# A change to a kernel

A Trainium2 kernel in Tile. Each change is traced through the code before it is run; then its result is given, and at the end why.

## The inputs

From the reference program:

~~~python
D_MODEL = 1024
BATCH = 1
SEQ = 512
DEPTH = 1
D_MIX = D_MODEL
HEAD_DIM = 64
D_RWKV = D_MIX // 2
D_NSA = D_MIX - D_RWKV
RWKV_HEADS = D_RWKV // HEAD_DIM
NSA_Q_HEADS = D_NSA // HEAD_DIM
NSA_KV_HEADS = 2
NSA_GROUP = NSA_Q_HEADS // NSA_KV_HEADS
D_KV = NSA_KV_HEADS * HEAD_DIM
LORA_W = 64
LORA_A = 64
LORA_G = 128
RWKV_SIZES = (D_RWKV, D_RWKV, D_RWKV, LORA_W, LORA_A, LORA_G)
N_RWKV_COLS = sum(RWKV_SIZES)
CMP_BLOCK = 32
CMP_STRIDE = 16
CMP_HIDDEN = 256
SEL_BLOCK = 64
SEL_TOPK = 16
WINDOW = 512
Q_BLOCK = 128
NSA_SIZES = (D_NSA, D_KV, D_KV, D_KV, D_KV, D_KV, D_KV, 3 * NSA_Q_HEADS)
N_NSA_COLS = sum(NSA_SIZES)
N_IN = N_RWKV_COLS + N_NSA_COLS
D_FF = -(-8 * D_MODEL // (3 * 256)) * 256
NORM_EPS = 1e-6
GN_EPS = 64e-5
NEG = -1e30
BIG = 1e30
DEPTH_2 = 2
MEM_LEN = 256
CONV_CH = D_MODEL // 4
CONV_WIDTH = 31
CONV_PAD = (CONV_WIDTH - 1) // 2
DIFF_HEADS = 4
DIFF_W = D_MODEL // 2
DIFF_DV = DIFF_W // DIFF_HEADS
DIFF_DH = DIFF_DV // 2
MEM_HEADS = 4
def setup_inputs(seed=0):
    out = dict(first_inputs(seed))
    for name, value in second_inputs(seed + 1).items():
        if name != "x":
            out[name + "_2"] = value
    return out
def setup_inputs(seed=0):
    import zlib
    import numpy as np
    out = dict(_drawn_inputs(seed))
    spreads = {}
    factors = {'norm1_g': 2.976,
     'rwkv_k_k': 44.72,
     'rwkv_k_a': 5.858,
     'rwkv_lnx_w': 53.248,
     'rwkv_lnx_b': 22.342,
     'nsa_pe_k': 26.89,
     'norm2_g': 10.521,
     'conv_b_2': 8.0,
     'conv_ln_g_2': 34.886,
     'conv_ln_b_2': 30.26,
     'lambda_q2_2': 4.333,
     'diff_norm_g_2': 22.869,
     'nsa_pe_v': 4.393,
     'mem_2': 4.582,
     'w_mem_kv_2': 4.281,
     'b_out_2': 4.93}
    for name, (base, spread) in spreads.items():
        noise = np.random.default_rng([zlib.crc32(name.encode()), seed]).standard_normal(out[name].shape)
        drawn = base * np.exp(spread * noise) if base else spread * noise
        out[name] = __import__('jax').numpy.asarray(drawn.astype(out[name].dtype))
    for name, factor in factors.items():
        out[name] = (out[name] * factor).astype(out[name].dtype)
    return out
~~~

## The kernel

This version passes the check below. Parts that the changes do not touch are left out, as marked.

~~~python
import math
from contextlib import ExitStack
import concourse.bass as bass
import concourse.tile as tile
from concourse import mybir
from concourse._compat import with_exitstack
F32 = mybir.dt.float32
F32R = mybir.dt.float32r
AF = mybir.ActivationFunctionType
OP = mybir.AluOpType
AX = mybir.AxisListType
PSUM = bass.MemoryType.PSUM
DRAM = bass.MemoryType.DRAM
T = 512
D = 1024
NT = T // 128
# ... lines 17 to 20 left out
             (32, 28), (46, 29), (64, 30), (91, 31), (512, None)]
def consts():
    import numpy as np
    p, t = np.arange(128)[:, None], np.arange(128)[None]
    q, x, c = p % 64, np.arange(64)[None], np.arange(512)[None]
    end = 16 * np.arange(31)[None, None] + 31 - 128 * np.arange(NT)[None, :, None] - p[:, :, None]
    hot = np.zeros((32, 1024))
    for (o0, b), (o1, _) in zip(T5_STARTS[:-1], T5_STARTS[1:]):
        hot[b, o0 + 511:o1 + 511] = 8.0
    a = [np.eye(128),
         np.full((128, 32), -0.5),
         np.where((t >= p) & (t // 64 == p // 64), -math.exp(-0.5), 0.0),
# ... lines 33 to 39 stand in the diff
    return {"k_a": cat(a), "k_b": cat(b), "k_hot": hot.astype(np.float32)}
@with_exitstack
def tile_hybrid_blocks(ctx: ExitStack, tc: tile.TileContext, I, out):
    nc = tc.nc
    dve, act, pool = nc.vector, nc.scalar, nc.gpsimd
    P = {"pin": False, "pinsp": True, "lo": dve, "cut": 1}
    class engine:
        def __init__(self, eng, key):
            self.eng, self.key = eng, key
        def __getattr__(self, op):
            def call(*a, **k):
                i = getattr(self.eng, op)(*a, **k)
                if P[self.key]:
                    tc.keep_in_program_order(i)
                return i
            return call
    pe, sp = engine(nc.tensor, "pin"), engine(nc.sync, "pinsp")
    def scope(st, name, bufs=1, **kw):
        return st.enter_context(tc.tile_pool(name=name, bufs=bufs, reuse_waits="tile", **kw))
    const = ctx.enter_context(tc.tile_pool(name="const", bufs=1))
    small = ctx.enter_context(tc.tile_pool(name="small", bufs=8))
# ... lines 61 to 69 stand in the diff
    def open_weights(st, raw, bufs, **kw):
        P["w"] = scope(st, "w", bufs, **kw)
        P["raw"] = raw
    def open_acc(st):
        P["acc"] = scope(st, "acc", 2, space=PSUM)
        P["tags"] = ["acx", "acc"]
    def acc_tile():
        P["tags"].append(P["tags"].pop(0))
        return P["acc"].tile([128, 512], F32, name="acc", tag=P["tags"][0])
    def sm(n, name, bufs=8):
        return small.tile([128, n], F32, name=name, tag=f"s{n}", bufs=bufs)
    def x_tile(name, dtype=F32):
        return xp.tile([128, 4, T], dtype, name=name, tag="x")
# ... lines 83 to 86 left out
    def toks(tt):
        return slice(tt * 128, (tt + 1) * 128)
    def xsel(X):
        return lambda k, tt: xk(X, k, toks(tt))
    def cols_of(name, vecs, dst):
        n = sum(v.shape[0] // 128 for v in vecs)
        rows = small.tile([128, 128], F32, name=name + "_rows", tag="rows", bufs=1)
        col, r = [], 0
        for v in vecs:
            k = v.shape[0] // 128
            sp.dma_start(rows[r:r + k, :], v.rearrange("(k p) -> k p", p=128))
            col.append(slice(r, r + k))
            r += k
        ps = bank("ps_cols", "pt")
        pe.transpose(ps[:, :n], rows[:n, :], ident[:n, :n])
        cols = dst.tile([128, n], F32, name=name)
        dve.tensor_copy(cols, ps[:, :n])
        return [cols[:, c] for c in col]
    def bcast_row(t, v, q=pool, pin=False):
        n = v.shape[0]
        i = q.dma_start(t, bass.AP(tensor=v.tensor, offset=v.offset, ap=[[0, 128], [1, n]]))
        if pin:
            tc.keep_in_program_order(i)
    def split_w(srcs, a, b, by_col=True, raw=None):
        if raw is None:
            raw = P["w"].tile([128, a, b], F32, name="wraw", tag="wraw", bufs=P["raw"])
        for dst, src in srcs:
            sp.dma_start(raw if dst is None else raw[:, :, dst] if by_col else raw[dst], src)
        wh = P["w"].tile([128, a, b], F32R, name="wh", tag="wh")
        wl = P["w"].tile([128, a, b], F32R, name="wl", tag="wl")
        act.copy(wh, raw)
        n = P["cut"] if P["lo"] is pool else 1
        for i in range(n):
            c = slice(i * a // n, (i + 1) * a // n)
            P["lo"].tensor_sub(wl[:, c], raw[:, c], wh[:, c].bitcast(F32))
# ... lines 122 to 126 left out
    def w_cols(w, cols):
        srcs, o = [], 0
        for c0, n in cols:
            srcs.append((slice(o, o + n), w[:, c0:c0 + n].rearrange("(k p) n -> p k n", p=128)))
            o += n
        return split_w(srcs, 8, 128)
    def fm_part(ps, wt, X, t0, t1):
        wh, wl = wt
        for k in range(8):
            mm3(ps[:, t0:t1], wh[:, k, :], wl[:, k, :], *xk(X, k, slice(t0, t1)), k == 0, k == 7)
    def fm_steps(ps, wt, X):
        wh, wl = wt
        for k in range(8):
            mm3(ps, wh[:, k, :], wl[:, k, :], *xk(X, k, slice(0, T)), k == 0, k == 7)
            if k % 2:
                yield
    def gemm_fm(w, cols, X, ntok=T):
        wt = w_cols(w, cols)
# ... lines 145 to 147 left out
    def gemm_fm_lead(jobs, X, mid=None, lo=(pool,)):
        ts, keep = [], P["lo"]
        for i, (w, cols) in enumerate(jobs):
            P["lo"] = lo[i % len(lo)]
            ts.append((acc_tile(), w_cols(w, cols)))
        P["lo"] = keep
# ... lines 154 to 158 left out
        return [ps for ps, _ in ts]
    def gemm_tm(w, k0, kt, n0, xs, evac, tail=2, rows=None, order=None, mid=None):
        ps = [acc_tile() for _ in range(NT)]
        chunks = []
        for c in order or range(0, kt, 2):
            n = min(2, kt - c)
            if rows:
                src = rows(w, k0 + c, n, slice(n0, n0 + 512))
            else:
                r0 = (k0 + c) * 128
                src = [(None, w[r0:r0 + n * 128, n0:n0 + 512].rearrange("(k p) n -> p k n", p=128))]
            chunks.append((c, n, src))
# ... lines 171 to 181 left out
        P["pin"] = mid is not None
        for tt in range(NT):
# ... lines 184 to 188 left out
    def rsqrt(o, v, n):
        pool.tensor_tensor(o, v, mhalf[:, :n], op=OP.pow)
    def half_stats(st, t, nh):
        dve.bn_stats(st[:, 6 * nh:6 * nh + 6], t[:, nh * 512:nh * 512 + 512])
    def rms_rstd(st, eps):
        mv, v, r = sm(2, "mv"), sm(1, "v"), sm(1, "r")
        dve.bn_aggr(mv, st)
        dve.scalar_tensor_tensor(v, mv[:, 0:1], mv[:, 0:1], mv[:, 1:2], op0=OP.mult, op1=OP.add)
        dve.tensor_scalar(v, v, eps, None, op0=OP.add)
        rsqrt(r, v, 1)
        return r
    def ln_inplace(t, stats, g_bc, b_bc, eps, cut=1, done=None):
        mv, v, r = sm(2, "mv"), sm(1, "v"), sm(1, "r")
        dve.bn_aggr(mv, stats)
        dve.tensor_scalar(v, mv[:, 1:2], eps, None, op0=OP.add)
        rsqrt(r, v, 1)
        for i in range(cut):
            c = slice(i * D // cut, (i + 1) * D // cut)
            dve.scalar_tensor_tensor(t[:, c], t[:, c], mv[:, 0:1], g_bc[:, c], op0=OP.subtract, op1=OP.mult)
            dve.scalar_tensor_tensor(t[:, c], t[:, c], r, b_bc[:, c], op0=OP.mult, op1=OP.add)
# ... lines 209 to 211 left out
    def to_feat(src, tt, X, a):
        TF.append(TF.pop(0))
        ps = bank("ps_t", TF[0], [128, 4, 128])
        for i in range(4):
            pe.transpose(ps[:, i, :], src[:, i * 128:(i + 1) * 128], ident)
        dh, dl = X[0][a][:, :, toks(tt)], X[1][a][:, :, toks(tt)]
        act.copy(dh, ps)
        dve.tensor_sub(dl, ps, dh.bitcast(F32))
    def stack_q(ps, e, q, bias=None):
        b, o = slice(64 * e, 64 * e + 64), slice(64 - 64 * e, 128 - 64 * e)
        if bias is None:
            act.copy(q[b], ps[b])
            dve.tensor_sub(q[o], ps[b], q[b].bitcast(F32))
        else:
            act.activation(q[b], ps[b], AF.Identity, bias=bias[b])
            dve.scalar_tensor_tensor(q[o], ps[b], bias[b], q[b].bitcast(F32), op0=OP.add, op1=OP.subtract)
    def stack_k(ps, e, kh, kl, bias=None):
        b = slice(64 * e, 64 * e + 64)
        for o in (slice(0, 64), slice(64, 128)):
            if bias is None:
                act.copy(kh[o], ps[b])
            else:
                act.activation(kh[o], ps[b], AF.Identity, bias=bias[b])
        for o in (slice(0, 64), slice(64, 128)):
            if bias is None:
                dve.tensor_sub(kl[o], ps[b], kh[b].bitcast(F32))
            else:
                dve.scalar_tensor_tensor(kl[o], ps[b], bias[b], kh[b].bitcast(F32), op0=OP.add, op1=OP.subtract)
# ... lines 240 to 249 left out
    tp = scope(stA, "mix1a", side="right")
    def tA(name, shape=None):
        return tp.tile(shape or [128, 512], F32, name=name, tag="t", bufs=8)
    def big(name, shape):
        return tp.tile(shape, F32, name=name, tag="big", bufs=5)
    misc = x_tile("misc")
    def on_all(name, v):
        t, row, one = big(name, [128, D]), misc[0:1, 0:2, :], misc[0:1, 2, 0:128]
        pool.memset(one, 1.0)
        sp.dma_start(row, v.rearrange("(o a n) -> o a n", o=1, a=2))
# ... lines 260 to 266 left out
    for tt in range(NT):
        t = big("xt", [128, D])
        sp.dma_start(t, x_in[toks(tt), :])
        xt.append(t)
        if tt == 0:
            sp.dma_start(ka, I["k_a"])
    X1 = new_x()
    junk = tA("junk", [128, 512])
    for tt in range(NT):
# ... lines 276 to 288 left out
        act.activation(dst, ps, AF.Copy, scale=omu[:, j:j + 1])
# ... lines 290 to 304 left out
        for tt in range(NT):
# ... lines 306 to 310 left out
        act.activation(k2, kf, AF.Square, scale=kkc[:, f:f + 1])
        act.activation(kr, kf, AF.Copy, scale=kkc[:, f:f + 1])
        sw, pw = tA("sw", [128, NT, 128]), bank("ps_w", "sc", [128, NT, 128])
        for tt in range(NT):
            pe.matmul(pw[:, tt, :], dwda[0:64, toks(tt)], w2s[0:64, f * 128:(f + 1) * 128], start=True, stop=True)
        dve.tensor_add(sw, pw, w0b[:, f * 128:(f + 1) * 128].unsqueeze(1).to_broadcast([128, NT, 128]))
        act.activation(sw, sw, AF.Tanh, scale=0.5)
# ... lines 318 to 327 left out
        act.activation(af, pa, AF.Tanh, bias=ha0[:, f:f + 1], scale=0.5)
# ... lines 329 to 333 left out
        for tt in range(NT):
# ... lines 335 to 337 left out
        act.activation(Ei, pl, AF.Exp, scale=-1.0)
        yield
        pi = bank("ps_i", "pt")
        for tt in range(NT):
# ... lines 342 to 375 left out
        for _ in range(3):
# ... lines 377 to 404 left out
        act.activation(sdg, sdg, AF.Tanh, scale=0.5)
        dve.tensor_scalar(sdg, sdg, 0.5, 0.5, op0=OP.mult, op1=OP.add)
    def compress(l8):
# ... lines 408 to 410 left out
        for nm in ("k", "v"):
            w1t.append(P["w"].tile([128, 4, 256], F32, name="w1t", tag="wraw", bufs=P["raw"]))
# ... lines 413 to 419 left out
    def vtk_steps():
        cols = [(slice(0, 128), nq + 896, 128), (slice(128, 280), nq + 1152, 152)]
# ... lines 422 to 430 left out
        for tt in range(NT):
# ... lines 432 to 472 left out
        for _ in range(n):
            if next(g, g) is g:
                return
    lead = gemm_fm_lead([(w_in, [(j * 128, 128)]) for j in (12, 4, 5, 6)], X1)
# ... lines 477 to 508 left out
        for _ in range((0, 0, 1, 3, 5, 9, 11, 12, 12).count(i)):
# ... lines 510 to 568 left out
    def q_load(n):
        raw, j, k4 = misc[:, n % 3, :].rearrange("p (k n) -> p k n", k=4), 1 + n // 2, n % 2 * 4
# ... lines 571 to 604 left out
    tp = scope(stC, "mix1c")
    RB = {"rg": 1, "rc": 1, "ry": 1, "ptb": 1}
    def tC(name, shape, bufs, tag=None, dtype=F32):
        return tp.tile(shape, dtype, name=name, tag=tag or name, bufs=bufs)
# ... lines 609 to 619 left out
    def nsa_compressed(j):
        bias, bc_ = tC("bias", [128, 2, T], 2), tC("bcmp", [128, NT, 2, 31], 1)
# ... lines 622 to 635 left out
        dve.tensor_reduce(m8, w, AX.X, OP.max, negate=True)
        on31 = lambda t: t.unsqueeze(3).to_broadcast([128, NT, 2, 31])
        dve.tensor_add(w, w, on31(m8))
        act.activation(w, w, AF.Exp, scale=0.125)
# ... lines 640 to 652 left out
    class nsa_unit:
        def __init__(u, j, qt, br, po):
            u.j, u.qt, u.br, u.po = j, qt, br, po
        def score(u):
            j, qt, br, n = u.j, u.qt, u.br, 128 * (u.qt + 1)
            bias = nsa[j][0]
# ... lines 659 to 762 left out
        py = rbank("ps_y", "ry", [128, 4, 64])
# ... lines 764 to 804 left out
    for c in range(8):
        tt, more = c // 2, c < 7
        seq.append((rwkv_rhs, c))
        if more:
            seq.append((rwkv_gram, c + 1, 0))
        seq.append((rwkv_solve, c))
# ... lines 811 to 813 left out
        if c % 2:
            if more:
                seq.append((rwkv_values, tt + 1))
            seq += [(rwkv_y, tt, 0), *last, (rwkv_y, tt, 1)]
        elif tt:
# ... lines 819 to 822 left out
    def q_steps(j):
        ps, ws = rbank("ps_q", "ry", [128, 512]), {}
        def split(k):
            wq = ws[k] = ws[k + 1] = tC("wq", [128, 2, 2, 128], 2, "yr", F32R)
            raw = raws[2 * j - 2 + k // 4][:, k % 4:k % 4 + 2]
            act.copy(wq[:, 0], raw)
            dve.tensor_sub(wq[:, 1], raw, wq[:, 0].bitcast(F32))
        split(0)
        for k in range(8):
# ... lines 832 to 834 left out
            mm3(ps, w[:, 0, k % 2, :], w[:, 1, k % 2, :], *xk(X1, k, slice(0, T)), k == 0, k == 7)
            if k % 4 == 3 and len(raws) < 6:
                raws.append(q_load(len(raws)))
# ... lines 838 to 844 left out
    def wout_rows(w, k, n, c):
        if k < 4:
            return [(slice(0, 128), w[k * 128:(k + n) * 128, c].rearrange("(k p) n -> p k n", p=128))]
        r = 512 + (k - 4) * 64
        return [(slice(64 * g, 64 * g + 64), w[r + 256 * g:r + 256 * g + 64 * n, c].rearrange("(k p) n -> p k n", p=64))
                for g in range(2)]
    def wout_split(c):
        raw = misc[:, 0:2, :]
        wts[c] = split_w(wout_rows(w_out, c, 2, slice(0, 512)), 2, 512, False, raw)
    def wo_part(c, tt):
# ... lines 855 to 858 left out
        for i in range(2):
            mm3(accs[tt], *xk(Y1, c + i, toks(tt)), wts[c][0][:, i, :], wts[c][1][:, i, :], c + i == 0, c + i == 7)
    def wo_steps():
        for tt in range(3):
# ... lines 863 to 865 left out
        for tt in range(3):
# ... lines 867 to 872 left out
    for j in range(4):
        po = []
        units += [nsa_unit(j, qt, br, po) for qt in QO for br in (1, 2)]
        comp.append(nsa_compressed(j))
    P["pin"] = True
    at, done = 0, 0
    def between(n=1):
# ... lines 880 to 882 left out
        if at == len(q_at) - 2:
            Y1[:] = new_x("y")
            g2s.append(tC("g2s", [128, 512], 1))
            sp.dma_start(g2s[0], I["rwkv_g2"][0])
# ... lines 887 to 892 left out
        if at in late:
# ... lines 894 to 899 left out
        if at in w_at:
            next(wgen)
    for _ in range(4):
        between()
    next(comp[0])
    for _ in range(4):
        between()
    next(comp[0])
    for i in range(34):
# ... lines 909 to 920 left out
        if i == 8:
            for h in range(4):
                sp.dma_start(skew[h], row[h:h + 1].to_broadcast([128, 1024]))
# ... lines 924 to 927 left out
    for tt in range(NT):
        pool.dma_start(y[tt], x_in[toks(tt), :])
    for _ in wgen:
# ... lines 931 to 934 left out
    cp = scope(ctx, "rows")
    def c4(name, shape=None, dtype=F32):
        return cp.tile(shape or [128, D], dtype, name=name, tag="c4", bufs=6)
    X2 = new_x()
    g2b = c4("g2b")
    bcast_row(g2b, I["norm2_g"][0])
    sts = [None] * NT
    def res_w1(nh):
        def f(tt, ps):
            h = y[tt]
            if nh == 0:
                sts[tt] = sm(12, "st")
            c = slice(nh * 512, nh * 512 + 512)
            dve.tensor_add(h[:, c], ps, h[:, c])
            half_stats(sts[tt], h, nh)
            if nh:
                r = rms_rstd(sts[tt], 1e-6)
                xn = c4("xn")
# ... lines 953 to 956 left out
    for tt in range(NT):
        wo_part(6, tt)
        res_w1(0)(tt, accs[tt])
    P["pin"] = False
# ... lines 961 to 965 left out
    def ffn(fp, up, w_down, parts, res, lead, pre=None, mid=None):
        j0 = 0
        for i, hk in enumerate(parts):
# ... lines 969 to 972 left out
            for j in range(j0, j0 + hk):
                hh, hl = (fp.tile([128, T], F32R, name=n, tag="hid", bufs=20) for n in ("hh", "hl"))
                h = up(j, lead.get(j))
                act.copy(hh, h)
                dve.tensor_sub(hl, h, hh.bitcast(F32))
                hid.append((hh, hl))
            def hsel(k, tt):
                return hid[k][0][:, toks(tt)], hid[k][1][:, toks(tt)]
# ... lines 981 to 986 left out
    lead = gemm_fm_lead([(w, [(j * 128, 128)]) for j in range(2) for w in (wg, wu)], X2, lo=(dve,))
    lead = {0: lead[0:2], 1: lead[2:4]}
    bc1 = [c4("bc") for _ in range(3)]
# ... lines 990 to 992 left out
    lay = []
    for l in range(2):
        lam0 = 0.8 - 0.6 * math.exp(-0.3 * l)
        cols = cols_of(
            f"c2{l}", [I[n + "_2"][l] for n in ("b_in", "conv_b", "conv_ln_g", "conv_ln_b")]
            + [I["conv_w_2"][l].rearrange("k c -> (k c)")], cp)
        half = [cp.tile([128, n], F32, name=f"half{n}{l}{i}") for i, n in enumerate((18, 2, 2))]
        for o, s in zip(half, (cols[0], cols[2], cols[3])):
            pool.tensor_scalar(o, s, 0.5, None, op0=OP.mult)
        lamt = c4("lamt", [128, 4, 64])
        for i, n in enumerate(("lambda_q1", "lambda_k1", "lambda_q2", "lambda_k2")):
            bcast_row(lamt[:, i, :], I[n + "_2"][l])
        ls = sm(2, "ls")
        for i in range(2):
            dve.tensor_tensor_reduce(lamt[:, 2 * i, :], lamt[:, 2 * i, :], lamt[:, 2 * i + 1, :], 1.0, 0.0,
                                     OP.mult, OP.add, ls[:, i:i + 1])
        act.activation(ls, ls, AF.Exp)
        nlam = cp.tile([128, 1], F32, name=f"nlam{l}")
        dve.scalar_tensor_tensor(nlam, ls[:, 1:2], -lam0, ls[:, 0:1], op0=OP.add, op1=OP.subtract)
# ... lines 1012 to 1018 stand in the diff
        act.activation(sg, pg, AF.Silu)
        dve.tensor_mul(sg, sg, pu)
        return sg
    def feats(tt, X):
        for a in range(2):
            to_feat(y[tt][:, 512 * a:512 * a + 512], tt, X, a)
    P["cut"] = 2
    def mid(tt, j):
        if (tt, j) in ((2, 3), (3, 2)):
            feats(tt - 2, nxt)
    def late_feats(X):
        return lambda i: feats(i + 1, X) if i in (1, 2) else None
    M = []
    def mem_feats():
        M[:] = [x_tile("mh", F32R), x_tile("ml", F32R)]
        M[:] = [m.rearrange("p a (b t) -> p (a b) t", b=2) for m in M]
        for mt in range(2):
            mr = c4("mr")
            pool.dma_start(mr, I["mem_2"][0][toks(mt), :])
            for a in range(2):
                TF.append(TF.pop(0))
                ps = bank("ps_t", TF[0], [128, 4, 128])
                for i in range(4):
                    pe.transpose(ps[:, i, :], mr[:, (4 * a + i) * 128:(4 * a + i + 1) * 128], ident)
                dh, dl = (m[:, 4 * a:4 * a + 4, toks(mt)] for m in M)
                act.copy(dh, ps)
                dve.tensor_sub(dl, ps, dh.bitcast(F32))
    def res1(i, last, nh):
        if last and nh:
            nxt[:] = new_x()
        def f(tt, ps):
            h = y[tt]
            c = slice(nh * 512, nh * 512 + 512)
            dve.tensor_add(h[:, c], ps, h[:, c])
            if last:
                if nh == 0:
                    sts[tt] = sm(12, "st"), sm(2, "sq")
# ... lines 1056 to 1059 left out
                if nh:
                    mv, v, r, s = sm(2, "mv"), sm(1, "v"), sm(1, "r"), sm(1, "s")
                    dve.tensor_add(v, sq[:, 0:1], sq[:, 1:2])
                    dve.tensor_scalar(v, v, 1.0 / D, 1e-6, op0=OP.mult, op1=OP.add)
                    dve.bn_aggr(mv, st)
                    dve.scalar_tensor_tensor(s, v, 1e-5, mv[:, 1:2], op0=OP.mult, op1=OP.add)
                    rsqrt(r, s, 1)
                    dve.scalar_tensor_tensor(h, h, mv[:, 0:1], bc1[1], op0=OP.subtract, op1=OP.mult)
                    dve.scalar_tensor_tensor(h, h, r, bc1[2], op0=OP.mult, op1=OP.add)
        return f
    with ExitStack() as st:
        fp = scope(st, "ffn1")
        ffn(fp, up1, I["ffn_w_down"][0], (8, 7, 7), res1, lead, mem_feats, mid)
    def res_ln(bc, scaled, last, nh, dst, pin=False):
        def f(tt, ps):
            h = y[tt]
            c = slice(nh * 512, nh * 512 + 512)
            if scaled:
                dve.scalar_tensor_tensor(h[:, c], h[:, c], ALPHA, ps, op0=OP.mult, op1=OP.add)
            else:
                i = dve.tensor_add(h[:, c], ps, h[:, c])
                if pin:
                    tc.keep_in_program_order(i)
            if last:
                if nh == 0:
                    sts[tt] = sm(12, "st")
                half_stats(sts[tt], h, nh)
                if nh:
                    ln_inplace(h, sts[tt], bc[0], bc[1], 1e-5, 2 if dst else 1, dst and (lambda c: dst(tt, c)))
        return f
    for l in range(2):
        X = list(nxt)
        stm = ExitStack()
# ... lines 1093 to 1133 stand in the diff
            wt = w_cols(wm, [(j * 128, 128)])
            ps = acc_tile()
            for k in range(8):
# ... lines 1137 to 1143 stand in the diff
            wh, wl = split_w([(None, wm[k4 * 128:(k4 + 4) * 128, 256:512]
                               .rearrange("(k p) n -> p k n", p=128))], 4, 256)
            for i in range(4):
                for mt in range(2):
                    mm3(pss[mt][:, 0:256], M[0][:, k4 + i, toks(mt)], M[1][:, k4 + i, toks(mt)], wh[:, i, :],
# ... lines 1149 to 1155 stand in the diff
        def v_steps():
            ps = [acc_tile() for _ in range(NT)]
            for c in range(0, 8, 2):
                wh, wl = split_w([(None, w_in2[c * 128:c * 128 + 256, 1536:2048]
                                   .rearrange("(k p) n -> p k n", p=128))], 2, 512)
                for tt in range(NT):
                    for k in range(2):
                        xh, xl = xk(X, c + k, toks(tt))
                        mm3(ps[tt], xh, xl, wh[:, k, :], wl[:, k, :], c + k == 0, c + k == 7)
                    if c == 6:
                        dve.tensor_add(vt2[:, tt, :], ps[tt], vb)
                    yield
        def head_proj(h, out):
# ... lines 1169 to 1171 left out
            for e in range(2):
                stack_k(ps, e, kt[:, 2 * e, :], kt[:, 2 * e + 1, :], bic[:, 8 + h:9 + h])
            ps, wt = acc_tile(), w_cols(w_in2, [((4 + h) * 128, 128)])
            yield from fm_steps(ps, wt, X)
            q = [lt("q", None, F32R, "q") for _ in range(2)]
            for e in range(2):
                stack_q(ps, e, q[e], bic[:, 4 + h:5 + h])
            W = c4("W", [128, 896])
# ... lines 1180 to 1182 left out
        def yk(k, s):
            return tuple(p[:, s] for p in ym[k])
        def feat_of(f, src, tag=None, dst=None):
            ps = tag("ps_t") if tag else bank("ps_t", "pt")
            for tt in range(NT):
                pe.transpose(ps[:, toks(tt)], src(tt), ident)
            if dst:
                ym[f] = [lt("ym", None, F32R, t) for t in dst]
            dh, dl = yk(f, slice(0, T))
            act.copy(dh, ps)
            dve.tensor_sub(dl, ps, dh.bitcast(F32))
        class unit:
            def __init__(u, h, qt, hd):
                u.h, u.qt, u.hd = h, qt, hd
            def score(u):
                q, kt, W = hp[u.h]
                qt, sums, es = u.qt, sm(2, "sums"), []
                for e in range(2):
                    ps = bank("ps_s", "sc")
                    scores(ps, q[e][:, toks(qt)], kt[:, 2 * e, :], kt[:, 2 * e + 1, :])
                    e_ = lt("e", tag="e")
                    nm = sm(1, "nm")
                    dve.tensor_tensor_reduce(e_, ps, W[:, 384 - 128 * qt:896 - 128 * qt], -0.125, 3e38,
                                             OP.add, OP.min, nm)
                    act.activation(e_, e_, AF.Exp, bias=nm, scale=-1.0, accum_out=sums[:, e:e + 1])
                    es.append(e_)
                rc, ra = sm(2, "rc"), sm(1, "ra")
                dve.reciprocal(rc, sums)
                dve.scalar_tensor_tensor(ra, rc[:, 1:2], nlam, sums[:, 0:1], op0=OP.mult, op1=OP.mult)
                dve.scalar_tensor_tensor(es[0], es[1], ra, es[0], op0=OP.mult, op1=OP.add)
                if qt == 0:
                    u.hd[:] = [None, sm(4, "f4"), sm(4, "ss4")]
# ... lines 1215 to 1217 left out
            def turn(u, e):
# ... lines 1219 to 1221 left out
                for k in range(NT):
                    pe.transpose(pt[:, k, :], u.e[:, toks(k)], ident)
                u.aT = lt("aT", [128, 4, 128], tag="aT")
                act.copy(u.aT, pt)
            def value(u):
# ... lines 1227 to 1230 left out
                for k in range(NT):
                    pe.matmul(u.po[:, qt, :], u.aT[:, k, :], vt2[:, k, h * 128:(h + 1) * 128],
                              start=k == 0, stop=k == NT - 1)
                jk = lt("jk", [128, 128], tag="jk")
                act.activation(jk, u.po[:, qt, :], AF.Square, accum_out=u.ss4[:, qt:qt + 1])
                if qt < NT - 1:
                    return
                v4, r4, f4 = sm(4, "v4"), sm(4, "r4"), u.f4
                dve.tensor_mul(v4, f4, f4)
                dve.tensor_mul(v4, v4, u.ss4)
                dve.tensor_scalar(v4, v4, 1.0 / 128, 1e-5, op0=OP.mult, op1=OP.add)
                rsqrt(r4, v4, 4)
                dve.tensor_mul(r4, r4, f4)
                for t in range(NT):
                    dve.scalar_tensor_tensor(mx[:, h, toks(t)], u.po[:, t, :], r4[:, t:t + 1], dng,
                                             op0=OP.mult, op1=OP.mult)
        class mem_unit:
            def __init__(u, qt):
                u.qt = qt
            def score(u):
                qt = u.qt
                u.sums = sm(4, "smem").rearrange("p (j e) -> p j e", e=2)
                u.prs, u.aT = [], []
                for e in range(2):
                    ps = bank("ps_s", "sc", [128, 2, 256])
                    for j in range(2):
                        scores(ps[:, j, :], qm[j][e][:, toks(qt)], mk[e][0][:, j, :], mk[e][1][:, j, :])
                    nm = sm(2, "nm2")
                    dve.tensor_reduce(nm, ps, AX.X, OP.max, negate=True)
                    dve.tensor_scalar(nm, nm, 0.125, None, op0=OP.mult)
                    pr = lt("pr", [128, 2, 256], tag="e")
                    for j in range(2):
                        act.activation(pr[:, j, :], ps[:, j, :], AF.Exp, bias=nm[:, j:j + 1], scale=0.125,
                                       accum_out=u.sums[:, j, e:e + 1])
                    u.prs.append(pr)
            def turn(u, e):
                pt = bank("ps_pt", "pt", [128, 2, 2, 128])
                for j in range(2):
                    for mt in range(2):
                        pe.transpose(pt[:, j, mt, :], u.prs[e][:, j, toks(mt)], ident)
                u.aT.append(lt("aT", [128, 2, 2, 128], tag="aT"))
                act.copy(u.aT[e], pt)
            def value(u):
                pm = bank("ps_pm", "po", [128, 2, 2, 64])
                for e in range(2):
                    for j in range(2):
                        c0 = (2 * j + e) * 64
                        for mt in range(2):
                            pe.matmul(pm[:, j, e, :], u.aT[e][:, j, mt, :], vm[:, mt, c0:c0 + 64],
                                      start=mt == 0, stop=mt == 1)
                rm = sm(4, "rm").rearrange("p (j e) -> p j e", e=2)
                dve.reciprocal(rm, u.sums)
                for j in range(2):
                    dve.tensor_mul(mm[j][:, u.qt, :].rearrange("p (e n) -> p e n", e=2), pm[:, j],
# ... lines 1285 to 1316 stand in the diff
            ps = gemm_fm(w_in2, [((16 + j) * 128, 128)], X)
            for e in range(2):
                stack_q(ps, e, qm[j][e], bic[:, 16 + j:17 + j])
        P["lo"] = dve
        hp = {}
        for _ in head_proj(0, hp):
            pass
        mm = [lt("mm", [128, NT, 128], tag="mm") for _ in range(2)]
        ym = {}
        bc = [c4("bc") for _ in range(2)]
        bcast_row(bc[0], I["ln1_g_2"][l])
        bcast_row(bc[1], I["ln1_b_2"][l])
        wo, accs = I["w_out_2"][l], {}
        def wo_part(nh, c, tts, ks):
# ... lines 1331 to 1335 left out
            for tt in tts:
                for k in ks:
                    first = (nh, tt) not in accs
                    if first:
                        P["tags"] = ["acc" if nh or tt < 2 else "acx"]
                        accs[nh, tt] = bank("acc", "sc") if nh and tt < 2 else acc_tile()
                    lh, ll = yk(k, toks(tt))
# ... lines 1343 to 1347 left out
        def fill_steps():
            yield from v_steps()
            P["tags"] = ["acc"]
            P["lo"] = pool
            for h in range(1, 4):
                for i, _ in enumerate(head_proj(h, hp)):
                    if h == 3 and i in (2, 5):
                        j = i // 3
                        feat_of(6 + j, lambda tt: mm[j][:, tt, :], xbank, ("mm", "mk"))
                    yield
            yield from wo_part(0, 6, (0,), (6, 7))
            Y = [x_tile("y", F32R) for _ in range(2)]
            for f in range(4):
                ym[2 + f] = [p[:, f, :] for p in Y]
            feat_of(2, lambda tt: mx[:, 0, toks(tt)], xbank)
# ... lines 1363 to 1365 left out
            feat_of(3, lambda tt: mx[:, 1, toks(tt)], xbank)
# ... lines 1367 to 1369 left out
            feat_of(4, lambda tt: mx[:, 2, toks(tt)])
# ... lines 1371 to 1375 left out
        def step(n):
            for _ in range(n):
                next(fill, None)
        units = [mem_unit(qt) for qt in range(NT)]
        for h in range(4):
            hd = []
            units += [unit(h, qt, hd) for qt in range(NT)]
        prev = late = None
        for i in range(22):
            u = units[i] if i < 20 else None
            if u:
                u.score()
# ... lines 1388 to 1403 stand in the diff
            if prev:
                prev.turn(1)
            step(1 if i < 4 else 0)
            if prev and i < 5:
                prev.value()
            if i == 12:
                bo = c4("bo")
                bcast_row(bo, I["b_out_2"][l], pin=True)
            if 14 <= i < 18:
                h = y[i - 14]
# ... lines 1414 to 1420 stand in the diff
        feat_of(5, lambda tt: mx[:, 3, toks(tt)])
        for _ in wo_part(1, 4, range(2), (4,)):
            pass
        X = new_x()
        evs = [res_ln(bc, False, True, nh, None, True) for nh in range(2)]
        for tt in range(NT):
            for nh in range(2 if tt < 2 else 1):
                for _ in wo_part(nh, 4, (tt,), (5,)):
                    pass
                evs[nh](tt, accs[nh, tt])
        for tt in (2, 3):
            for c in WO[::2]:
                for _ in wo_part(1, c, (tt,), (c, c + 1)):
# ... lines 1434 to 1437 left out
        P["tags"] = ["acx", "acc"]
        stm.close()
        wu2 = I["w_up_2"][l]
        lead = gemm_fm_lead([(wu2, [(j * 128, 128)]) for j in range(4)], X, late_feats(X))
        P["lo"] = dve
        P["pin"] = False
        bc = [c4("bc") for _ in range(2)]
        bcast_row(bc[0], I["ln2_g_2"][l])
        bcast_row(bc[1], I["ln2_b_2"][l])
        def up2(j, ld):
            ps = ld or gemm_fm(wu2, [(j * 128, 128)], X)
            h = fp.tile([128, T], F32, name="h2", tag="ft", bufs=3)
# ... lines 1450 to 1452 left out
        def store(tt, c):
            sp.dma_start(out[0][toks(tt), c], y[tt][:, c])
# ... lines 1455 to 1458 left out
        with ExitStack() as st:
            fp = scope(st, "ffn2")
            ffn(fp, up2, I["w_down_2"][l], (8, 8, 8, 8), res2, dict(enumerate(lead)),
# ... lines 1462 to 1469 left out
def kernel(**inputs):
# ... lines 1471 to 1481 left out
    out = nc.dram_tensor("out_0_dram", (1, T, D), F32, kind="ExternalOutput").ap()
# ... lines 1483 to 1486 left out
~~~

## The check

Each version is built for the chip and then run in the instruction-level simulator with its race detector on. The run must end, and the outputs must be finite and agree with the reference within bounds. A version can fail by a data race, a semaphore race, a deadlock, NaN or inf, wrong values, a read of memory that it has not written, or a refusal by the build. The simulator fills memory that was never written with NaN and refuses most reads of bytes that still belong to an earlier tile. Tile gives a tile its slot at its first write; tiles of one tag take their slots in the order in which the code first writes them, while other ready work may be reordered; a deadlock over slots is found when the kernel is built.

## Change 1, to the kernel above

~~~diff
--- before.py
+++ after.py
@@ -33,7 +33,8 @@
          p // 64 == np.arange(2)[None],
          np.concatenate([q < x, q <= x], 1),
          q < x,
-         p >= 31]
+         p >= 31,
+         p % 32 == np.arange(32)[None]]
     b = [np.where(c - 384 - p <= 0, c - 384 - p, -1e33),
          np.where(end <= 0, end, -1e33).reshape(128, -1)]
     cat = lambda v: np.concatenate([np.asarray(m, np.float32) for m in v], 1)
@@ -61,9 +62,10 @@
     wk = ctx.enter_context(tc.tile_pool(name="wk", bufs=1, space=PSUM))
     dram = ctx.enter_context(tc.tile_pool(name="dram", bufs=1, space=DRAM))
     xp = scope(ctx, "x", 8)
-    ka = const.tile([128, 483], F32, name="ka")
+    ka = const.tile([128, 515], F32, name="ka")
     ident, mhalf, tri, hones = ka[:, 0:128], ka[:, 128:160], ka[:, 160:288], ka[:, 288:290]
     gmask, nmask, gm = ka[:, 290:418], ka[:, 418:482], ka[:, 482:483]
+    quarter = ka[:, 483:515]
     PSB = {"sc": 2, "pt": 1, "po": 1}
     def bank(name, tag, shape=None):
         return wk.tile(shape or [128, 512], F32, name=name, tag=tag, bufs=PSB[tag])
@@ -1012,7 +1014,26 @@
         dng = cp.tile([128, 128], F32, name=f"dng{l}")
         bcast_row(dng, I["diff_norm_g_2"][l])
         pool.tensor_scalar(dng, dng, 1.0 - lam0, None, op0=OP.mult)
-        lay.append((*cols, *half, dng, nlam))
+        wpad = c4("wpad", [128, 2, 40])
+        pool.memset(wpad, 0.0)
+        pool.tensor_copy(wpad[:, :, 3:34], cols[4].rearrange("p (k f) -> p f k", f=2))
+        pool.tensor_copy(wpad[:, :, 39], cols[1])
+        wpd = dram.tile([256, 40], F32, name=f"wpd{l}")
+        sp.dma_start(wpd.rearrange("(f p) i -> p f i", f=2), wpad)
+        by_g = wpd.rearrange("(g c) i -> c g i", c=32)
+        wv, cbx = c4("wv", [128, 8, 36]), cp.tile([128, 8], F32, name=f"cbx{l}")
+        for q in range(4):
+            sp.dma_start(wv[32 * q:32 * q + 32], by_g[:, :, q:q + 36])
+            sp.dma_start(cbx[32 * q:32 * q + 32], by_g[:, :, 39])
+        taps = []
+        for i in range(9):
+            tp_ = c4("taps", [128, 32, 32])
+            w32 = wv.rearrange("p g m -> p (g m)")[:, 32 * i:32 * i + 32]
+            pool.tensor_mul(tp_, w32.unsqueeze(2).to_broadcast([128, 32, 32]),
+                            quarter.unsqueeze(1).to_broadcast([128, 32, 32]))
+            taps.append(dram.tile([128, 1024], F32, name=f"taps{l}{i}"))
+            sp.dma_start(taps[-1], tp_.rearrange("p a b -> p (a b)"))
+        lay.append((*cols, *half, dng, nlam, cbx, taps))
     def up1(j, ld):
         pg, pu = ld or (gemm_fm(wg, [(j * 128, 128)], X2), gemm_fm(wu, [(j * 128, 128)], X2))
         sg = fp.tile([128, T], F32, name="sg", tag="ft", bufs=3)
@@ -1093,41 +1114,27 @@
         m2 = scope(stm, "mix2")
         def lt(name, shape=None, dtype=F32, tag="l"):
             return m2.tile(shape or [128, T], dtype, name=name, tag=tag,
-                           bufs={"l": 3, "e": 5, "q": 4, "aT": 3, "mk": 5, "jk": 2, "cv": 2, "mm": 2}[tag])
-        bic, cbc, cgc, cbb, cwc, hb, hg, hbb, dng, nlam = lay[l]
+                           bufs={"l": 4, "e": 5, "q": 4, "aT": 2, "mk": 5, "jk": 1, "U": 1, "mm": 2}[tag])
+        bic, cbc, cgc, cbb, cwc, hb, hg, hbb, dng, nlam, cbx, taps = lay[l]
         w_in2 = I["w_in_2"][l]
         P["lo"] = pool
         lead = gemm_fm_lead([(w_in2, [(j * 128, 128)]) for j in (2, 0, 3, 1)], X, late_feats(X))
-        uc = [c4("uc", [128, T + 30]) for _ in range(2)]
+        ud = dram.tile([256, 4, 136], F32, name=f"ud{l}")
         for f in range(2):
-            pool.memset(uc[f][:, 0:15], 0.0)
-            pool.memset(uc[f][:, T + 15:T + 30], 0.0)
+            uc = c4("uc", [128, 4, 136])
+            pool.memset(uc, 0.0)
             sg = lt("sg")
             act.activation(sg, lead[2 * f], AF.Tanh, bias=hb[:, 2 + f:3 + f], scale=0.5)
             dve.tensor_scalar(sg, sg, 0.5, 0.5, op0=OP.mult, op1=OP.add)
-            dve.scalar_tensor_tensor(uc[f][:, 15:T + 15], lead[2 * f + 1], bic[:, f:f + 1], sg,
+            ps4, sg4 = (t.rearrange("p (a b) -> p a b", b=4) for t in (lead[2 * f + 1], sg))
+            dve.scalar_tensor_tensor(uc[:, 3, 3:131], ps4[:, :, 0], bic[:, f:f + 1], sg4[:, :, 0],
                                      op0=OP.add, op1=OP.mult)
-        cv = [lt("cv", tag="cv") for _ in range(2)]
-        def conv(f, k0, k1):
-            wc = cwc.rearrange("p (k f) -> p k f", f=2)[:, :, f]
-            for k in range(k0, k1):
-                u = uc[f][:, k:k + T]
-                if k == 0:
-                    (dve, pool)[f].tensor_scalar(cv[f], u, wc[:, 0:1], cbc[:, f:f + 1], op0=OP.mult, op1=OP.add)
-                elif f == 0:
-                    i = dve.scalar_tensor_tensor(cv[f], u, wc[:, k:k + 1], cv[f], op0=OP.mult, op1=OP.add)
-                    if k == k0:
-                        tc.keep_in_program_order(i)
-                else:
-                    m = lt("cm")
-                    i = act.mul(m, u, wc[:, k:k + 1])
-                    if k == k0:
-                        tc.keep_in_program_order(i)
-                    pool.tensor_add(cv[f], cv[f], m)
-        def conv2(k0, k1):
-            for f in range(2):
-                conv(f, k0, min(k1, 31))
-        conv2(0, 4)
+            dve.scalar_tensor_tensor(uc[:, 0:3, 4:132].rearrange("p q a -> p a q"), ps4[:, :, 1:4],
+                                     bic[:, f:f + 1], sg4[:, :, 1:4], op0=OP.add, op1=OP.mult)
+            sp.dma_start(ud[f * 128:f * 128 + 128], uc)
+        U = lt("U", [128, 8, 136], tag="U")
+        for q in range(4):
+            sp.dma_start(U[32 * q:32 * q + 32], ud.rearrange("(g c) q a -> q c g a", c=32)[q])
         wm = I["w_mem_kv_2"][l]
         mk = [[lt("mk", [128, 2, 256], F32R, "mk") for _ in range(2)] for e in range(2)]
         for j in range(2):
@@ -1137,7 +1144,6 @@
                 mm3(ps[:, 0:256], wt[0][:, k, :], wt[1][:, k, :], M[0][:, k, :], M[1][:, k, :], k == 0, k == 7)
             for e in range(2):
                 stack_k(ps[:, 0:256], e, mk[e][0][:, j, :], mk[e][1][:, j, :])
-        conv2(4, 8)
         vm = lt("vm", [128, 2, 256], tag="mk")
         pss = [acc_tile() for _ in range(2)]
         for k4 in range(0, 8, 4):
@@ -1149,7 +1155,6 @@
                         wl[:, i, :], k4 + i == 0, k4 + i == 7)
         for mt in range(2):
             act.copy(vm[:, mt, :], pss[mt][:, 0:256])
-        conv2(8, 12)
         vt2 = x_tile("vt2")
         vb = lt("vb")
         bcast_row(vb, I["b_in_2"][l][1536:2048], pin=True)
@@ -1285,32 +1290,50 @@
                                    rm[:, j, :].unsqueeze(2).to_broadcast([128, 2, 64]))
         def xbank(name, shape=None):
             return P["acc"].tile(shape or [128, 512], F32, name=name, tag="acx")
-        def conv_norm(tt):
-            pc = xbank("ps_c")
-            for f in range(2):
-                pe.transpose(pc[:, f * 128:(f + 1) * 128], cv[f][:, toks(tt)], ident)
-            st_, mv, v, r = sm(6, "st6"), sm(2, "mv"), sm(1, "v"), sm(1, "r")
-            dve.bn_stats(st_, pc[:, 0:256])
-            dve.bn_aggr(mv, st_)
-            dve.tensor_scalar(v, mv[:, 1:2], 1e-5, None, op0=OP.add)
-            rsqrt(r, v, 1)
-            z = lt("z", [128, 256])
-            dve.tensor_scalar(z, pc[:, 0:256], mv[:, 0:1], r, op0=OP.subtract, op1=OP.mult)
+        cvs, cvn = [], {}
+        def conv(i):
+            tp_ = lt("tp", [128, 4, 128])
+            sp.dma_start(tp_.rearrange("p a b -> p (a b)"), taps[i // 2][:, i % 2 * 512:i % 2 * 512 + 512])
+            for n in range(4):
+                g, j = divmod(4 * i + n, 9)
+                if g % 4 == 0 and j == 0:
+                    cvs.append(xbank("ps_cv", [128, 4, 128]))
+                pe.matmul(cvs[g // 4][:, g % 4, :], tp_[:, n, :], U[:, g, j:j + 128], start=j == 0, stop=j == 8)
+                if g % 4 == 3 and j == 8:
+                    cv = cvn[g // 4] = lt("cv", [128, 4, 128])
+                    dve.tensor_add(cv, cvs[g // 4], cbx[:, g - 3:g + 1].unsqueeze(2).to_broadcast([128, 4, 128]))
+        def conv_norm():
+            z, st_ = lt("z", [128, 4, 2, 128], tag="U"), sm(48, "st48", 2).rearrange("p (q h s) -> p q h s", q=4, h=2)
+            pcs = []
+            for h in range(2):
+                pc = xbank("ps_c", [128, 4, 128])
+                for g in range(4):
+                    pe.transpose(pc[:, g, :], cvn[h][:, g, :], ident)
+                pcs.append(pc.rearrange("p g (q c) -> p g q c", q=4))
+                for q in range(4):
+                    dve.bn_stats(st_[:, q, h, :], pcs[h][:, :, q, :])
+            mv, v, r = sm(8, "mv8").rearrange("p (q s) -> p q s", q=4), sm(4, "v"), sm(4, "r")
+            for q in range(4):
+                dve.bn_aggr(mv[:, q, :], st_[:, q].rearrange("p h s -> p (h s)"))
+            dve.tensor_scalar(v, mv[:, :, 1], 1e-5, None, op0=OP.add)
+            rsqrt(r, v, 4)
+            for h in range(2):
+                for q in range(4):
+                    dve.tensor_scalar(z[:, q, h, :].rearrange("p (g c) -> p g c", g=4), pcs[h][:, :, q, :], mv[:, q, 0:1], r[:, q:q + 1],
+                                      op0=OP.subtract, op1=OP.mult)
             return z
-        def conv_feat(tt, z):
-            pz = xbank("ps_z")
-            for f in range(2):
-                pe.transpose(pz[:, f * 128:(f + 1) * 128], z[:, f * 128:(f + 1) * 128], ident)
-            hu, th = lt("hu", [128, 2, 128]), lt("th", [128, 2, 128])
-            for f in range(2):
-                for o, fn in ((hu, AF.Identity), (th, AF.Tanh)):
-                    act.activation(o[:, f, :], pz[:, f * 128:(f + 1) * 128], fn, bias=hbb[:, f:f + 1],
-                                   scale=hg[:, f:f + 1])
-            dve.scalar_tensor_tensor(th, th, 1.0, hu, op0=OP.add, op1=OP.mult)
-            for f in range(2):
-                dh, dl = yk(f, toks(tt))
-                act.copy(dh, th[:, f, :])
-                dve.tensor_sub(dl, th[:, f, :], dh.bitcast(F32))
+        def conv_feat(f, z):
+            pz = xbank("ps_z", [128, 4, 128])
+            for q in range(4):
+                pe.transpose(pz[:, 3 - q, :], z[:, q, f, :], ident)
+            hu, th = lt("hu", [128, 4, 128]), lt("th", [128, 4, 128])
+            for o, fn in ((hu, AF.Identity), (th, AF.Tanh)):
+                act.activation(o, pz, fn, bias=hbb[:, f:f + 1], scale=hg[:, f:f + 1])
+            u = lt("u")
+            dve.scalar_tensor_tensor(u.rearrange("p (a q) -> p q a", q=4), th, 1.0, hu, op0=OP.add, op1=OP.mult)
+            dh, dl = yk(f, slice(0, T))
+            act.copy(dh, u)
+            dve.tensor_sub(dl, u, dh.bitcast(F32))
         qx = x_tile("qm", F32R)
         qm = [[qx[:, 2 * j + e, :] for e in range(2)] for j in range(2)]
         for j in range(2):
@@ -1388,16 +1411,17 @@
             step(1 if i > 3 and i % 2 else 2)
             if prev:
                 prev.turn(0)
-            tt, back = divmod(i - 7, 2)
-            if tt in range(4):
-                if i == 7:
+            if 4 <= i < 10:
+                for n in range(3 * i - 12, 3 * i - 9):
+                    conv(n)
+            if i == 10:
+                z = conv_norm()
+            if i in (12, 13):
+                if i == 12:
                     cvh = c4("cvh", [128, 2, T], F32R)
                     for f in range(2):
                         ym[f] = [cvh[:, f, :], lt("ym", None, F32R, "mk")]
-                if back:
-                    conv_feat(tt, z)
-                else:
-                    z = conv_norm(tt)
+                conv_feat(i - 12, z)
             if late and i > 5:
                 late.value()
             step(1)
@@ -1414,7 +1438,6 @@
                 tc.keep_in_program_order(dve.scalar_tensor_tensor(h, h, ALPHA, bo, op0=OP.mult, op1=OP.add))
             if i == 4:
                 mx = x_tile("mx")
-            conv2(12 + 4 * i, 16 + 4 * i)
             late, prev = prev, u
         for _ in fill:
             pass
~~~

### Trace

1. Diff, hunk by hunk.
 - `consts` gains a 32-column matrix, and `ka` grows to 515 columns with the view `quarter`.
 - The `lay` loop adds `wpad`, `wv`, nine `taps` tiles (tag c4), `cbx`, and DRAM tiles `wpd` and `taps{l}{i}`.
 - `lt` bufs: l 3→4, aT 3→2, jk 2→1, cv removed, U added.
 - `uc` becomes [128,4,136], goes to DRAM `ud`, and is read back as `U`. The 31-tap `conv`/`conv2` chain is removed.
 - New `conv`, `conv_norm` and `conv_feat` use acx banks, s48, s8 and s4. Their calls move to i=4..13.

2. Constants. Earlier widths are 128+32+128+2+128+64+1 = 483, and +32 = 515. `quarter` is columns 483:515, and `p % 32 == np.arange(32)[None]` has shape (128,32). The one DMA `sp.dma_start(ka, I["k_a"])` fills it. The declaration of `k_a` is left out.

3. Tap layout. `cols[4]` has 62 columns (row = 2k+f), so "p (k f) -> p f k" gives [128,2,31], which fits `wpad[:, :, 3:34]`; the bias goes to 39. The memset covers the rest first. In `wpd` the row is f·128+p, the channel. `by_g[:, :, q:q+36]` reaches 3:39 for q=3 and misses the bias column. So `wv[32q+c, g, m]` is tap m+q-3 of channel 32g+c, or zero. It has 8·36 = 288 columns = 9·32, so i=0..8 covers it exactly.

4. Is the convolution the same sum? `uc[:, 3, 3:131]` holds u[4a] at A=a+3; `uc[:, 0:3, 4:132]` holds u[4a+q+1] at A=a+4. Both give time 4A+q-15. Matmul (g,j) has output row (r,c) and sums w[4j+r+q-3]·u[4(j+a)+q-15]. With y[t]=Σw[k]u[t+k-15] this gives t=4a+3-r. Largest A is 8+127=135, inside 136, and the unwritten edges are zero by memset. `pz[:, 3 - q, :]` puts time 4a+s in slot s, and "p (a q) -> p q a" writes index 4a+s. The order is right.

5. Trips of `conv`. i=4 runs 0..2, i=7 runs 9..11, i=9 runs 15..17: 18 calls of four, 72 = 8·9 matmuls. conv(0): g=0, j=0..3. conv(8): index 35 is g=3, j=8, giving cv for half 0. conv(9): index 36 opens the second bank. conv(17): index 71 is g=7, j=8, and `cbx[:, 4:8]` is right. `taps[i // 2]` with half `i % 2` holds 512 columns, four matrices.

6. Several groups share a bank. The Trainium skill's PSUM page says a starting matmul clears the written bits of the whole bank. Each g finishes its nine before g+1 starts, and a clear does not touch data, so finished groups keep their sums. The DVE add reads bank 0 only after g=3 ends.

7. Can the acx slots (two) lock up? `v_steps` yields 16 times, and i=0..3 take 2+1+1 = 4 steps each, so it is drained before conv(0); `P["tags"] = ["acc"]` follows. Then come cvs0, cvs1, and pc0, pc1 at i=10, when both cvs have been read into cv. The printed `fm_steps` calls suggest eight yields a head (three lines of `head_proj` are left out). Head 3 then starts at step 17 after i=3; steps used through i=9 are 15. feat_of(6) is step 19 (i=11) and feat_of(7) step 22 (i=12), both after `conv_norm`. pz0 and pz1 follow at i=12 and 13, before any `wo_part` that holds acx. Each wait points to earlier work.

8. Tag l, four slots. Both sg and vb are done by i=3. tp rotates; cv0 takes a slot at conv(8), leaving three. cv1 comes at conv(17). After `conv_norm` both are free; hu, th, u take three and f=1 reuses them. Among the tp tiles, a load waits for earlier matmuls, whose loads come earlier in the code.

9. aT with two slots. A mem unit makes two and its `value` runs in the same iteration (`i < 5`). Unit 4's aT is made at i=5 and read by `late.value()` at i=6. At most unit 5's is beside it, and unit 6's comes at i=7. Two are enough. jk with one slot only serialises.

10. U and z share one slot: U's last matmul is conv(17) at i=9, z's first write is i=10. U takes 4352 bytes, z 4096.

11. c4, six slots: bc1 holds three during the `lay` loop; wv holds one and taps rotate in two, each freed by its store. In the mixer the two `uc` are now freed early, so bc, W, cvh and bo have more room.

12. ym[0] and ym[1] are written whole at i=12 and 13; before, the last piece was at i=14. The mk tag has five slots, and its old tiles end by i=4. The first wo step falls at about i=13 and uses ks (6, 7), so no read comes early.

13. Operands. GpSimd touches only SBUF. `dve.tensor_add(cv, cvs..., cbx...)` has one PSUM input. The `tensor_scalar` calls in `conv_norm` that write z take [128,1] scalars. st48 is 4·2·6 and `bn_aggr` takes 12 values, as `rms_rstd` does. `bn_stats` now gets a [128,4,32] view where it had a flat row; the Trainium skill does not say how it treats that, so this is a residual risk. The cbx load has 4-byte runs: the DMA page makes it one descriptor per element, 256 per load, far under 65,535.

14. Space. mix2: +2048 -2048 -512 -4096 +4352 = -256 bytes. Const, s48 and cbx add some hundreds of bytes; the total cannot be formed.

15. DRAM hand-offs (`wpd`, `taps`, `ud`) are Tile tiles, written before their reads in code order, so Tile places the waits.

16. No fault follows from the printed lines. The riskiest new access is `U[:, g, j:j + 128]` through `ud`, closed by the 136-wide zeroed `uc` and Tile's tracking of `ud`. The remaining doubts are the three-dimensional `bn_stats` view and space. A pass is forecast.

Verdict before the run: it passes the check (chance of passing: 75 in 100).

### Result

The version passed the check. It also gave the right result on a Trainium2 chip.

## Why change 1 passed

A near version deadlocked:

~~~text
DeadlockException: Deadlock detected!
Tile wraw_7939 (needed by I-7940, InstDMACopy from kernel.py::52) is waiting for a slot of tag 'wraw' (without tag= or offset=, a tile's tag is its name) of pool 'w' (bufs=2); all of that tag's slots are held by tp_7783, tp_7874.
Tile ps_cv_7785 (needed by I-7786, InstMatmult from kernel.py::52) is waiting for a slot of tag 'acx' of pool 'acc' (bufs=2); all of that tag's slots are held by acc_7702, acc_7704.
If the tiles on a line above must be live at the same time, raise bufs= for their tag or give some of them another tag.
  line 1505, in kernel: with tile.TileContext(nc, schedule_with_timeline_sim=True) as tc:
~~~

From that version to this one:

~~~diff
--- before.py
+++ after.py
@@ -1115,5 +1115,5 @@
         def lt(name, shape=None, dtype=F32, tag="l"):
             return m2.tile(shape or [128, T], dtype, name=name, tag=tag,
-                           bufs={"l": 3, "e": 5, "q": 4, "aT": 3, "mk": 5, "jk": 1, "U": 1, "mm": 2}[tag])
+                           bufs={"l": 4, "e": 5, "q": 4, "aT": 2, "mk": 5, "jk": 1, "U": 1, "mm": 2}[tag])
         bic, cbc, cgc, cbb, cwc, hb, hg, hbb, dng, nlam, cbx, taps = lay[l]
         w_in2 = I["w_in_2"][l]
@@ -1293,8 +1293,8 @@
         cvs, cvn = [], {}
         def conv(i):
-            tp_ = P["w"].tile([128, 8, 128], F32, name="tp", tag="wraw", bufs=P["raw"])
-            sp.dma_start(tp_.rearrange("p a b -> p (a b)"), taps[i])
-            for n in range(8):
-                g, j = divmod(8 * i + n, 9)
+            tp_ = lt("tp", [128, 4, 128])
+            sp.dma_start(tp_.rearrange("p a b -> p (a b)"), taps[i // 2][:, i % 2 * 512:i % 2 * 512 + 512])
+            for n in range(4):
+                g, j = divmod(4 * i + n, 9)
                 if g % 4 == 0 and j == 0:
                     cvs.append(xbank("ps_cv", [128, 4, 128]))
@@ -1304,5 +1304,5 @@
                     dve.tensor_add(cv, cvs[g // 4], cbx[:, g - 3:g + 1].unsqueeze(2).to_broadcast([128, 4, 128]))
         def conv_norm():
-            z, st_ = c4("z", [128, 4, 2, 128]), sm(48, "st48", 2).rearrange("p (q h s) -> p q h s", q=4, h=2)
+            z, st_ = lt("z", [128, 4, 2, 128], tag="U"), sm(48, "st48", 2).rearrange("p (q h s) -> p q h s", q=4, h=2)
             pcs = []
             for h in range(2):
@@ -1412,6 +1412,7 @@
             if prev:
                 prev.turn(0)
-            if 1 <= i < 10:
-                conv(i - 1)
+            if 4 <= i < 10:
+                for n in range(3 * i - 12, 3 * i - 9):
+                    conv(n)
             if i == 10:
                 z = conv_norm()
~~~

The place most likely to break was slot order: nine-step accumulation in `xbank("ps_cv", ...)` competes for the two acx slots with `v_steps`, which takes `[acc_tile() for _ in range(NT)]` and so two acx tiles as well.

In the near version `if 1 <= i < 10:` called `conv(i - 1)` from i=1, while `v_steps` was unfinished. Its `tp_` came from `P["w"]` under tag wraw. The message shows two waits: `ps_cv_7785` waits for acx, held by `acc_7702` and `acc_7704`; `wraw_7939` waits for wraw, held by `tp_7783` and `tp_7874`. Likely those two accumulators belong to `v_steps`, whose next `split_w` needs wraw; the tp tiles cannot be freed until their matmuls get `ps_cv`. Neither side can move.

The passing version changes both sides of it. `if 4 <= i < 10:` starts the convolution after `v_steps` has yielded all 16 times (2+1+1 steps in each of i=0..3), so both acx tiles are read by `dve.tensor_add(vt2[:, tt, :], ps[tt], vb)` earlier in the code. And `tp_ = lt("tp", [128, 4, 128])` takes taps out of the weight tag. Which of the two alone would suffice is not run. The rule comes from the message: a slot is freed only when its holder is done.

The trace in hindsight. Step 7 decided it: "so it is drained before conv(0)" is the ordering that the near version lacked. Step 8 adds the other half, tp in tag l, without noting that it keeps taps out of wraw.

One detail of step 7 is false: `head_proj` is cut in two places (lines 1169 to 1171 and 1180 to 1182), not by three lines alone, and only one `fm_steps` call is printed in it, so four of the eight yields are assumed. Step 7's later positions (steps 17, 19, 22) rest on the left-out lines of `head_proj`, as it says; step 12's "about i=13" rests on them too, without saying so. Step 14 could not form the space total.

The pass settles the doubts on the `bn_stats` view and on space; the chip run gave the right result as well.

To carry over. When new matmuls are interleaved with a step generator that holds accumulators of the same PSUM tag, count the generator's yields against the step calls, and check whether the new operand's tile shares a tag with loads that the generator still needs.
